# A change to a kernel

A Trainium2 kernel in raw Bass. Each change is traced through the code before it is run; then its result is given, and at the end why.

## The inputs

From the reference program:

~~~python
D_MODEL = 1024
BATCH = 1
SEQ = 256
DEPTH = 2
N_A_LAYERS = max(1, DEPTH // 2)
N_B_LAYERS = DEPTH - N_A_LAYERS
D_RNN = 1536
N_RNN_BLOCKS = 16
RNN_BLOCK = D_RNN // N_RNN_BLOCKS
CONV_WIDTH = 4
RGLRU_C = 8.0
D_FF = -(-8 * D_MODEL // (3 * 256)) * 256
N_HEADS = 16
N_KV_GROUPS = 4
HEADS_PER_GROUP = N_HEADS // N_KV_GROUPS
D_QK = 96
D_V = 64
ROPE_DIMS = D_QK // 4
ROPE_THETA = 500000.0
CMP_BLOCK = 32
CMP_STRIDE = 16
CMP_HIDDEN = 256
SEL_BLOCK = 64
SEL_TOPK = 8
WINDOW = 512
Q_BLOCK = 128
N_BRANCH = 3
EPS = 1e-6
DEPTH_2 = 1
CHUNK = 64
N_PREV_CHUNKS = 8
BAND = (N_PREV_CHUNKS + 1) * CHUNK
HEAD_DIM = 64
H_A = 8
H_B = 4
V_DIM_B = 2 * HEAD_DIM
W_A = H_A * HEAD_DIM
QK_B = H_B * 2 * HEAD_DIM
W_B = H_B * V_DIM_B
REL_CLIP = 128
N_REL = 2 * REL_CLIP + 1
ROT_DIM = HEAD_DIM // 4
D_FF_2 = 4 * D_MODEL
LN_EPS = 1e-5
RMS_EPS = 1e-5
NEG_INF = -1e30
DEEPNORM_ALPHA = (2.0 * DEPTH_2) ** 0.25
DEEPNORM_BETA = (8.0 * DEPTH_2) ** -0.25
N_GATES = 2
def setup_inputs(seed=0):
    out = dict(first_inputs(seed))
    for name, value in second_inputs(seed + 1).items():
        if name != "x":
            out[name + "_2"] = value
    return out
def setup_inputs(seed=0):
    import zlib
    import numpy as np
    out = dict(_drawn_inputs(seed))
    spreads = {}
    factors = {'norm_g': 3.971,
     'a_conv_b': 3.758,
     'a_b_ra': 8.0,
     'a_b_ix': 8.0,
     'kv_norm_g': 8.0,
     'cmp_pos_k': 8.0,
     'cmp_pos_v': 12.178,
     'b_gate_bias': 52.41,
     'b_gate_2': 6.33,
     'rel_bias_2': 2.995,
     'lambda_q1_2': 8.0,
     'lambda_k1_2': 8.0,
     'lambda_q2_2': 46.568,
     'lambda_k2_2': 36.936,
     'subln_g_2': 5.672,
     'ln1_b_2': 2.708,
     'ln2_b_2': 2.798}
    for name, (base, spread) in spreads.items():
        noise = np.random.default_rng([zlib.crc32(name.encode()), seed]).standard_normal(out[name].shape)
        drawn = base * np.exp(spread * noise) if base else spread * noise
        out[name] = __import__('jax').numpy.asarray(drawn.astype(out[name].dtype))
    for name, factor in factors.items():
        out[name] = (out[name] * factor).astype(out[name].dtype)
    return out
~~~

## The kernel

This version passes the check below. Parts that the changes do not touch are left out, as marked.

~~~python
from contextlib import ExitStack
import numpy as np
import concourse.bass as bass
from concourse import mybir
from concourse.alu_op_type import AluOpType as ALU
ACT = mybir.ActivationFunctionType
AX_X = mybir.AxisListType.X
F32 = mybir.dt.float32
F32R = mybir.dt.float32r
BF16 = mybir.dt.bfloat16
I32 = mybir.dt.int32
P = 128
S = 256
NT = S // P
D = 1024
KD = D // P
# ... lines 17 to 19 left out
RB = 96
# ... lines 21 to 26 left out
H1, G1, DQK, DV = 16, 4, 96, 64
ROT1 = 24
# ... lines 29 to 34 stand in the diff
LAM_INIT = 0.2
EPS2 = 1e-5
# ... lines 37 to 40 left out
N_RAW, N_SPLIT = 4, 3
# ... lines 42 to 65 left out
SIGNALS = (
    "rounded", "low_done", "unit_used", "gates_zeroed",
    "half_set", "consts_cast", "added", "squared", "stat_done", "rstd_done", "zn_act", "zn_dve",
    "turned", "xt_hi", "xt_lo", "q_turned", "in_hi", "in_lo", "x2_hi", "x2_lo", "acc_done", "scaled", "spread", "rep",
    "rep_read",
    "zero_pad", "xb_made", "tap0", "conv", "ch_made", "xc_ready", "gelu", "gates_done", "sig_r", "sig_i", "gated",
# ... lines 72 to 78 stand in the diff
    "bias_masked", "angle", "sined", "rope2", "lam_sums", "lam_exp", "small_done", "x2_ready", "qk_made",
    "rot2", "pair_turned", "pair_dve", "scored2", "nmax2", "probs2", "mixed2", "p2_turned", "pT2", "valued2",
# ... lines 81 to 84 left out
def build(nc, a, out):
    with ExitStack() as top:
        def sb(name, shape, dt, stack=top):
            return stack.enter_context(nc.sbuf_tensor(name, shape, dt))
        def semaphore(name):
            return top.enter_context(nc.semaphore(name))
        sig = {name: semaphore(name) for name in SIGNALS}
# ... lines 92 to 95 left out
        s_gb1 = semaphore("gate_bias_landed")
# ... lines 97 to 118 left out
        rstd = sb("rstd", [P, 8], F32)
# ... lines 120 to 125 left out
        banks = [top.enter_context(nc.psum_tensor(f"bank{i}", [P, 512], F32)) for i in range(8)]
        ph = ExitStack()
# ... lines 128 to 134 left out
        yy = xb[:, :, 0:S]
# ... lines 136 to 142 stand in the diff
        w2v = sb("w2v", [P, 2, DV], F32, ph)
        pos_k = sb("pos_k", [DQK, CB], F32, ph)
        pos_v = sb("pos_v", [P, CB // 2], F32, ph)
# ... lines 146 to 157 stand in the diff
        pT = [sb(f"pT{i}", [P, 512], F32, ph) for i in range(NB1)]
        o1 = sb("o1", [P, NT, H1 * DV], F32, ph)
        nm1 = sb("nm1", [P, NT, H1, 2], F32, ph)
        dn1 = sb("dn1", [P, NT, H1, 2], F32, ph)
        rd1 = sb("rd1", [P, NT, H1, 2], F32, ph)
        ph.close()
        ph = ExitStack()
# ... lines 165 to 178 left out
        va = sb("va", [P, NT, WA], F32, p2)
        qb = zn[:, :, 0:WA]
        kb = zn[:, :, WA:2 * WA]
        vb = sb("vb", [P, NT, WA], F32, p2)
# ... lines 183 to 201 left out
        ident = c_("ident", P)
        work_f = flat(work[:, :, :])
        units, U = [], {}
        def add_w(key, src3):
            U[key] = len(units)
            units.append(("w", src3))
        def rows(w, k0, nk, c0, nc_):
            return w[k0 * P:(k0 + nk) * P, c0:c0 + nc_].rearrange("(k p) n -> p k n", p=P)
# ... lines 210 to 232 left out
        for s_ in range(4):
            for k0 in (0, 4):
                add_w(("kv", s_, k0 // 4), rows(a["kv_w"], k0, 4, 512 * s_, min(512, KV - 512 * s_)))
# ... lines 236 to 245 stand in the diff
        w_in2 = a["w_in_2"][0]
        for s_, c0 in ((7, 2 * WA), (8, 3 * WA), (9, 4 * WA), (10, 5 * WA)):
            if s_ == 8:
                for u in range(4):
                    add_w(("qa", u), rows(w_in2, 0, KD, 256 * u, 256))
            for k0 in (0, 4):
                add_w(("slab2", s_, k0 // 4), rows(w_in2, k0, 4, c0, 512))
        for u in range(8):
            add_w(("gates2", u), rows(w_in2, 0, KD, 6 * WA + 256 * u, 256))
        for c0 in range(2):
# ... lines 256 to 261 left out
        def gate_pieces(g, slot):
            base, first = (0, 256, 640), (0, 0, P)
            res = []
            for m, w in enumerate((a["a_w_ra"], a["a_w_ix"])):
                for b in range(GRP):
                    r0 = RB * b
                    while r0 < RB * (b + 1):
# ... lines 269 to 273 left out
                        r0 = r1
            return res
        def pair_pieces(what, slot):
            w, k0, c0, n = what
# ... lines 278 to 282 left out
        def width(u):
            kind, src = units[u]
            if kind == "gates":
                return 1792, P
            return (UNIT, P) if kind == "pair" else (src.shape[1] * src.shape[2], src.shape[0])
        raw_at, at = {}, [0] * N_RAW
        for u in range(NU):
# ... lines 290 to 296 stand in the diff
                    U[("down", 2, 15)]]
        def acc_wait(i, b):
            return (sig["acc_done"], 3 * i + b + 1) if b < 3 else (sig["unit_used"], ACC_LAST[i] + 1)
        tiles = {(0, 0): 0, (0, 1): 1, (1, 0): 2, (1, 1): 3, (1, 2): 4, (2, 1): 5, (2, 2): 6}
        rnn_uses = [(kind, n, j) for kind, n in order0 for j in range(3 if kind == "g" else 1)]
        rnn_place = {use: x_ for x_, use in enumerate(rnn_uses)}
# ... lines 303 to 314 left out
        for i in range(NS1 + 4):
# ... lines 316 to 320 left out
            if i >= 4 and steps[i - 4][2] == 3:
                t, g, _ = steps[i - 4]
# ... lines 323 to 359 left out
        def sync_program(sp):
# ... lines 361 to 363 left out
            for u, (kind, src) in enumerate(units):
# ... lines 365 to 375 left out
                else:
                    p_, k_, n_ = src.shape
# ... lines 378 to 385 left out
        def gpsimd_program(pool):
# ... lines 387 to 408 left out
            pool.dma_start(gb[:, :], a["gate_bias"][0:1, :].to_broadcast([P, 3 * H1])).then_inc(s_gb1, 16)
            pool.dma_start(w2k[:, :, :], a["cmp_w2_k"].rearrange("(m p) n -> p m n", p=P)).then_inc(s_w2, 16)
            pool.dma_start(w2v[:, :, :], a["cmp_w2_v"].rearrange("(m p) n -> p m n", p=P)).then_inc(s_w2, 16)
# ... lines 412 to 423 stand in the diff
            pool.dma_start(pos_i[:, :], a["positions"]).then_inc(s_b2, 16)
            for i, nm in enumerate(("lambda_q1_2", "lambda_k1_2", "lambda_q2_2", "lambda_k2_2")):
                pool.dma_start(lamv[:, i, :], a[nm][0:1, :].to_broadcast([P, HD])).then_inc(s_b2, 16)
            pool.dma_start(subg[:, :], a["subln_g_2"][0:1, :].to_broadcast([P, 2 * HD])).then_inc(s_b2, 16)
# ... lines 428 to 440 left out
        def tensor_program(pe):
            def mm(out_, lhs, rhs, start, stop):
                return pe.matmul(out_, lhs, rhs, start=start, stop=stop, skip_group_check=True)
            def tr(out_, x, n=P):
                return pe.transpose(out_, x, ident[0:n, 0:n])
            def take(key):
                u = U[key]
                pe.wait_ge(sig["low_done"], u + 1)
                return whi[u % N_SPLIT], wlo[u % N_SPLIT]
            def three(out_, stat_, mov, cols_s, cols_m, start, stop):
                (sh, sl), (mh_, ml_) = stat_, mov
                mm(out_, cols_s(sh), cols_m(mh_), start, False)
                mm(out_, cols_s(sh), cols_m(ml_), False, False)
                return mm(out_, cols_s(sl), cols_m(mh_), False, stop)
# ... lines 455 to 612 left out
            def project_pieces(s_, key, xh, xl, w, banks_, waits, after=None, aside=None):
                for hf in range(2):
                    hi, lo = take((*key, hf))
                    for t, bk in enumerate(banks_):
                        if hf == 0:
                            for wait in waits[t]:
                                pe.wait_ge(*wait)
                        m = piece(banks[bk][:, 0:w], t, hf, hi, lo, xh, xl, w, after, aside)
                        if t == 1:
                            m.then_inc(sig["unit_used"], 1)
                        elif hf == 1:
                            m.then_inc(sig["slab_t0"], 1)
                        yield
            def slab_done(s_):
                return [(sig["slab_act"], s_ + 1)], [(sig["slab_dve"], s_ + 1)]
            def kv_slab(s_):
                waits = {0: ([], []), 1: ([], [(sig["added"], 8)]), 2: slab_done(0),
                         3: ([(sig["x2_lo"], 8)], [(sig["x2_lo"], 8)])}[s_]
                for _ in project_pieces(s_, ("kv", s_), xth, xtl, min(512, KV - 512 * s_), SLAB_BANKS[s_], waits,
                                        1 if s_ == 0 else None, opening(1, 1) if s_ == 0 else None):
                    pass
            def keys_T(off, n_out, waits, bks, twice=False):
                for g, bk in zip((0, 2), bks):
                    for wait in waits[g // 2]:
                        pe.wait_ge(*wait)
                    dh = n_out // 2 if twice else n_out
# ... lines 639 to 654 stand in the diff
            hidT = work_f[:, 2 * CH:2 * CH + 4 * G1 * NC].rearrange("p (x h c) -> p x h c", x=2, h=2)
            vcs = [kv[:, x_, 0:2 * 4 * DV].rearrange("p (g j v) -> p g j v", g=2, j=4) for x_ in range(NT)]
            pc = work_f[:, 1024:2048].rearrange("p (t h c) -> p t h c", t=NT, h=H1)
            pcT = work_f[:, 0:1024].rearrange("p (t g s) -> p t g s", t=NT, g=G1)
            def hidden(n):
# ... lines 660 to 679 left out
                m.then_inc(sig["unit_used"], 1)
            def hidden_T(x_):
                bk = 2 + x_
                pe.wait_ge(sig["hid"], x_ + 1)
                for h_ in range(2):
# ... lines 685 to 692 stand in the diff
                next(q_parts)
                next(q_parts)
            def heads_T(t, g, bank, signal):
                for j in range(4):
                    h = 4 * g + j
# ... lines 698 to 706 stand in the diff
            def scores_c(g, slots):
                for t, slot in enumerate(slots):
                    if g == 0:
                        pe.wait_ge(sig["kc"], 1)
# ... lines 711 to 733 left out
            m.then_inc(sig["kc_made"], 1)
            load_c(0, (0, 2), [(sig["keys_act"], 4), (sig["hidT"], 1)])
            q_unit()
            hidden(5)
            scores_c(0, (0, 1))
# ... lines 739 to 761 stand in the diff
                    load_c(2, (7, 0), [b7_before[("c", 2)], (sig["headsc_dve"], 2)])
# ... lines 763 to 785 left out
            def load_group(k):
                t, g, _ = steps[4 * k]
# ... lines 788 to 794 stand in the diff
                t, g, j = steps[i]
                k, nk, bk, slot = i // 4, P * (t + 1), s_bank[i % 3], (i // 4) % 4
# ... lines 797 to 800 left out
                elif i == 2:
                    pe.wait_ge(sig["slab_act"], 7)
# ... lines 803 to 811 left out
            def weights_T(i):
                t, g, j = steps[i]
                bk = t_bank[i % 2]
                if i >= 2:
                    pe.wait_ge(sig["pT_dve"] if i % 2 else sig["pT_act"], i // 2)
# ... lines 817 to 823 stand in the diff
                m.then_inc(sig["p_turned"], 1)
            def values1(i):
                t, g, j = steps[i]
                k = i // 4
                bk = k % 2
# ... lines 829 to 854 left out
            for t in range(NT):
                pe.wait_ge(sig["o_added"], max(o_at[(t, g)] for g in range(G1)))
                for k in range(KD):
# ... lines 858 to 860 left out
                    if t == NT - 1:
                        m.then_inc(sig["turned"], 1)
            for u4 in range(4):
                hi, lo = take(("w_o", u4))
                if u4 == 0:
                    pe.wait_ge(sig["xt_lo"], 2 * KD)
                accumulate(2, hi, lo, xth, xtl, 2 * u4, u4 == 0, u4 == 3,
                           (lambda: turn_quarter(2, 2, 0)) if u4 == 3 else None)
            ffn(1, FF1, 2, 2, lambda: turn_quarter(3, 3, 0))
            def slab2(s_):
                if s_ == 7:
                    return project_pieces(s_, ("slab2", s_), xth, xtl, 512, (4, 5), ([], []), 3, opening(3, 3))
                waits = slab_done(s_ - 1) if s_ > 8 else ([(sig["qk_made"], 1)], [(sig["qk_made"], 2)])
                return project_pieces(s_, ("slab2", s_), xth, xtl, 512, (2, 3), waits)
            for _ in slab2(7):
                pass
            for u4 in range(4):
                hi, lo = take(("qa", u4))
                project_T(hi, lo, QK_BANK[u4], xth, xtl).then_inc(sig["unit_used"], 1)
                if u4 == 0:
                    pe.wait_ge(sig["half_set"], 2)
                    pe.wait_ge(sig["spread"], 1)
                    mm(banks[0][:, 0:S], ones[:, :], rot_tmp[:, 0, 0:S], True, True).then_inc(sig["rep"], 1)
            def pair_T(src, pair, n):
                if n == 0:
                    pe.wait_ge(sig["qk_made"], 4)
# ... lines 887 to 889 left out
                for j in range(2):
                    for t in range(NT):
                        h = 2 * pair + j
                        m = tr(banks[7][:, S * j + P * t:S * j + P * (t + 1)], src[:, t, P * h:P * (h + 1)])
                m.then_inc(sig["pair_turned"], 1)
            def slabs_b():
                yield from slab2(8)
                for n_, _ in enumerate(slab2(9)):
                    if n_ < 2:
                        pair_T(qb, n_, n_)
                    yield
                for n_, _ in enumerate(slab2(10)):
                    if n_ >= 2:
                        pair_T(kb, n_ - 2, n_)
                    yield
            def gates_b(c):
                u8, j = c // 2, c % 2
                hi, lo = take(("gates2", u8))
                bank = gate2_bank(c)
                if c == 0:
                    pe.wait_ge(sig["pair_dve"], 4)
                elif c < 3:
                    pe.wait_ge(sig["slab_act"] if c == 1 else sig["slab_dve"], 11)
                elif c in (7, 8):
                    pe.wait_ge(sig["ob_ready"], c - 6)
                else:
                    pe.wait_ge(sig["gate2_read"], c - 2)
                m = project_T(hi, lo, bank, xth, xtl, chunks=(j,), offs=(0,))
                m.then_inc(sig["unit_used"] if j else sig["gate2_done"], 1)
            def scores2(i):
                kind, h, t = steps2[i]
                nk = P * (t + 1)
                if kind == "a":
                    bk = s2_banks(i)[0]
                    if i == 0:
                        pe.wait_ge(sig["qk_made"], 4)
                    if i < 2:
                        pe.wait_ge(sig["slab_dve"] if i else sig["slab_act"], 8)
                    else:
                        pe.wait_ge(sig["probs2"], i - 1)
                    r0 = HD * (h % 2)
                    mm(banks[bk][:, 0:nk], qaT[r0:r0 + HD, h // 2, P * t:P * (t + 1)],
                       kaT[r0:r0 + HD, h // 2, 0:nk], True, True).then_inc(sig["scored2"], 1)
# ... lines 933 to 935 left out
                for s2 in range(2):
                    r0 = HD * s2
# ... lines 938 to 955 left out
            def values2(i):
                kind, h, t = steps2[i]
                pe.wait_ge(sig["pT2"], i + 1)
                v, w, b0 = (va, HD, 0) if kind == "a" else (vb, 2 * HD, 2)
                bk = b0 + t
                if i == 0:
                    pe.wait_ge(sig["slab_act"], 8)
                    pe.wait_ge(sig["slab_dve"], 8)
                if kind == "b" and h == 0:
                    pe.wait_ge(sig["gate2_read"], 5 + t)
                    pe.wait_ge(sig["slab_act"], 11)
                    pe.wait_ge(sig["slab_dve"], 11)
                for x_ in range(t + 1):
                    m = mm(banks[bk][:, w * h:w * (h + 1)], pT2[i % NB2][:, P * x_:P * (x_ + 1)],
                           v[:, x_, w * h:w * (h + 1)], x_ == 0, x_ == t)
                m.then_inc(sig["valued2"], 1)
# ... lines 972 to 1020 left out
        def scalar_program(act):
            own = Steps(sig["act_own"])
            split_next = [0]
            def fn(out_, x, func, bias=0.0, scale=1.0, accum=None):
                return act.activation(out_, x, func, bias=bias, scale=scale, accum_out=accum)
            def split_ahead(key, beyond=2):
                while split_next[0] <= min(U[key] + beyond, NU - 1):
                    u = split_next[0]
                    split_next[0] += 1
                    n, np_ = width(u)
                    act.wait_ge(raw_landed[u % N_RAW], raw_at[u])
                    if u >= N_SPLIT:
                        act.wait_ge(sig["unit_used"], u - N_SPLIT + 1)
                    act.copy(whi[u % N_SPLIT][0:np_, 0:n], raw[u % N_RAW][0:np_, 0:n]).then_inc(sig["rounded"], 1)
# ... lines 1035 to 1235 left out
            def keys_T(n_, dst, n_out, bk):
                act.wait_ge(sig["keys_turned"], 2 * n_ + 1)
                act.copy(dst, banks[bk][0:n_out, :].rearrange("p (g s) -> p g s", g=2)).then_inc(sig["keys_act"], 1)
# ... lines 1239 to 1242 left out
            hid = work_f[0:G1 * NC, 0:2 * CH].rearrange("p (x n) -> p x n", x=2)
# ... lines 1244 to 1258 left out
            def hidden(n):
                split_ahead(("hid", n))
                if n in (3, 5):
                    x_ = n // 2 - 1
                    act.wait_ge(sig["unit_used"], U[("hid", n)] + 1)
                    act.wait_ge(sig["bv_split"], 2)
                    fn(hid[:, x_, :], banks[2 + x_][0:G1 * NC, 0:CH], ACT.Gelu_apprx_tanh).then_inc(sig["hid"], 1)
            def q_unit(c):
                s_, hf = c // 2, c % 2
                split_ahead(("q", s_, hf))
                if hf:
# ... lines 1270 to 1276 stand in the diff
                if g >= 2:
                    act.wait_ge(sig["scored_c"], 2 * g)
                act.copy(qT[slot][:, :, :],
                         banks[bank][0:DQK, :].rearrange("p (h s) -> p h s", h=4)).then_inc(sig["headsc_act"], 1)
# ... lines 1281 to 1289 left out
            q_unit(3)
            hidden(4)
            load_c(0, 2, 1)
# ... lines 1293 to 1300 stand in the diff
                if r in (0, 2):
                    load_c(2 + r // 2, 0, 3)
                elif r == 6:
                    act.wait_ge(sig["pc_shift"], 1)
                    fn(pcv, pcv, ACT.Exp).then_inc(sig["pc_exp"], 1)
# ... lines 1306 to 1368 left out
            def slab2(s_, dst, scale):
                split_ahead(("slab2", s_, 0))
                yield
                yield
                split_ahead(("slab2", s_, 1))
                act.wait_ge(sig["slab_t0"], s_ + 1)
                act.wait_ge(sig["scaled"], 2)
                fn(dst[:, 0, :], banks[SLAB2_BANKS[s_][0]][:, :], ACT.Copy, scale=scale).then_inc(sig["slab_act"], 1)
                yield
                yield
            for _ in slab2(7, va, rstd[:, 0:1]):
                pass
            for u4 in range(4):
                split_ahead(("qa", u4))
                if u4 == 0:
                    act.wait_ge(sig["rep"], 1)
                    act.copy(rep[:, :], banks[0][:, 0:S]).then_inc(sig["rep_read"], 1)
            def slabs_b():
                yield from slab2(8, qb, rstd[:, 2:3])
                yield from slab2(9, kb, rstd[:, 0:1])
                yield from slab2(10, vb, rstd[:, 0:1])
            def gates_b(c):
                u8, j = c // 2, c % 2
                if j == 0:
                    split_ahead(("gates2", u8))
                act.wait_ge(sig["gate2_read"], c + 1)
                fn(gT[:, c, :], gT[:, c, :], ACT.Sigmoid, bias=v_("bgate", c)).then_inc(sig["gate2_sig"], 1)
            def softmax2(i):
# ... lines 1397 to 1405 left out
                c0 = HA + 2 * h
# ... lines 1407 to 1456 left out
        def vector_program(dve):
# ... lines 1458 to 1461 left out
            def ts(out_, x, s1, s2, op0, op1=ALU.bypass):
                return dve.tensor_scalar(out_, x, s1, s2, op0, op1)
            def stt(out_, x, s, y, op0, op1):
                return dve.scalar_tensor_tensor(out_, x, s, y, op0, op1)
            def split_ahead(key, beyond=2):
                while split_next[0] <= min(U[key] + beyond, NU - 1):
                    u = split_next[0]
                    split_next[0] += 1
                    n, np_ = width(u)
                    r, h, l = raw[u % N_RAW][0:np_], whi[u % N_SPLIT][0:np_], wlo[u % N_SPLIT][0:np_]
                    dve.wait_ge(sig["rounded"], u + 1)
                    tt(l[:, 0:n], r[:, 0:n], h[:, 0:n].bitcast(F32), ALU.subtract).then_inc(sig["low_done"], 1)
# ... lines 1474 to 1564 left out
            dve.tensor_copy(ident_b[:, :], c_("ident", P)).then_inc(sig["consts_cast"], 1)
# ... lines 1566 to 1680 left out
            def keys_T(n_, dst, n_out, bk):
                dve.wait_ge(sig["keys_turned"], 2 * n_ + 2)
                dve.tensor_copy(dst, banks[bk][0:n_out, :].rearrange("p (g s) -> p g s",
                                                                     g=2)).then_inc(sig["keys_dve"], 1)
# ... lines 1685 to 1702 left out
            kview = lambda o: kv[:, :, o:o + G1 * DQK].rearrange("p t (g d) -> p t g d", g=G1)
            hidT = work_f[:, 2 * CH:2 * CH + 4 * G1 * NC].rearrange("p (x h c) -> p x h c", x=2, h=2)
# ... lines 1705 to 1711 stand in the diff
            sum_k = work_f[0:DQK, 0:n_k].rearrange("p (l g c) -> p g c l", g=G1, c=NC)
            kl = kcmpT.rearrange("p g (c l) -> p g c l", l=CS)
            dve.wait_ge(sig["keys_act"], 1)
            dve.wait_ge(sig["keys_dve"], 1)
# ... lines 1716 to 1727 left out
            sum_v = work_f[:, 0:n_v].rearrange("p (k g c) -> p g c k", g=G1, c=NC)
# ... lines 1729 to 1732 left out
            for odd in range(2):
                ps_ = slice(DV * odd, DV * odd + DV)
# ... lines 1735 to 1740 left out
            for i in range(2):
                dve.wait_ge(sig["bv_round"], i + 1)
                tt(flat(htl[i][:, :, :])[:, 0:half_v], work_f[:, half_v * i:half_v * (i + 1)],
                   flat(hth[i][:, :, :])[:, 0:half_v].bitcast(F32), ALU.subtract).then_inc(sig["bv_split"], 1)
            dve.wait_ge(sig["slab_act"], 2)
            dve.wait_ge(sig["slab_dve"], 2)
            rope(kview(off_ks), G1, ROT1, tc1, ts1).then_inc(sig["rope_done"], 1)
            kv_slab(3)
            dve.wait_ge(sig["slab_act"], 4)
            dve.wait_ge(sig["slab_dve"], 4)
            dve.wait_ge(sig["rope_done"], 1)
# ... lines 1752 to 1760 stand in the diff
                if hf:
# ... lines 1762 to 1768 stand in the diff
                if g >= 2:
# ... lines 1770 to 1774 left out
                dve.wait_ge(sig["rope_done"], 2)
# ... lines 1776 to 1790 left out
            dve.wait_ge(sig["kc_made"], 1)
            dve.tensor_copy(kcT[:, :], banks[1][0:DQK, 0:G1 * NC]).then_inc(sig["kc"], 1)
            load_c(0, 0, 0)
            q_unit(4)
            split_ahead(("hid", 5))
# ... lines 1796 to 1817 stand in the diff
                [P, NT, H1, NC])
            nmax, den, wgt = scl[:, 0], scl[:, 1], scl[:, 2]
            wide = lambda x: x[:, :, :, None].to_broadcast([P, NT, H1, NC])
# ... lines 1821 to 1895 left out
            def values1(i):
# ... lines 1897 to 1905 left out
                src = banks[(i // 4) % 2][:, :].rearrange("p (h b v) -> p h b v", h=4, b=2)
# ... lines 1907 to 1981 left out
            tt(rot_tmp[:, 0, 0:S].rearrange("p (t q) -> p t q", t=NT), ident[:, None, :].to_broadcast([P, NT, P]),
               rstd[:, 0:NT, None].to_broadcast([P, NT, P]), ALU.mult).then_inc(sig["spread"], 1)
            def slab2(s_, dst, scale):
                split_ahead(("slab2", s_, 0))
                yield
                yield
                split_ahead(("slab2", s_, 1))
                yield
                dve.wait_ge(sig["unit_used"], U[("slab2", s_, 1)] + 1)
                dve.wait_ge(sig["scaled"], 2)
                ts(dst[:, 1, :], banks[SLAB2_BANKS[s_][1]][:, :], scale, None, ALU.mult).then_inc(sig["slab_dve"], 1)
                yield
            for _ in slab2(7, va, rstd[:, 1:2]):
                pass
            for u4 in range(4):
                split_ahead(("qa", u4))
                if u4 == 0:
# ... lines 1999 to 2006 left out
                stt(dst[:, pair, :], banks[QK_BANK[u4]][:, :].rearrange("p (c s) -> p c s", c=2),
                    (RS, 1.0)[u4 // 2], rep[:, None, :].to_broadcast([P, 2, S]), ALU.mult,
                    ALU.mult).then_inc(sig["qk_made"], 1)
# ... lines 2010 to 2012 left out
                                banks[7][:, :].rearrange("p (h s) -> p h s", h=2)).then_inc(sig["pair_dve"], 1)
            def rotated(s_, x):
                dve.wait_ge(sig["slab_act"], s_ + 1)
                dve.wait_ge(sig["slab_dve"], s_ + 1)
                if s_ == 8:
                    dve.wait_ge(sig["q_rot"], 4)
                    dve.wait_ge(sig["rope2"], 1)
                else:
                    dve.wait_ge(sig["rot2"], 1)
                rope(x.rearrange("p t (h d) -> p t h d", h=8), 8, ROT2, rope_c2, rope_s2).then_inc(sig["rot2"], 1)
            def slabs_b():
                yield from slab2(8, qb, rstd[:, 3:4])
                rotated(8, qb)
                for n_, _ in enumerate(slab2(9, kb, rstd[:, 1:2])):
                    if n_ < 2:
                        pair_T(qbT, n_, n_)
                    yield
                rotated(9, kb)
                for n_, _ in enumerate(slab2(10, vb, rstd[:, 1:2])):
                    if n_ >= 2:
                        pair_T(kbT, n_ - 2, n_)
                    yield
            def gates_b(c):
# ... lines 2036 to 2039 left out
                else:
                    dve.wait_ge(sig["unit_used"], U[("gates2", u8)] + 1)
                tt(gT[:, c, :], banks[gate2_bank(c)][:, 0:S], rep[:, :], ALU.mult).then_inc(sig["gate2_read"], 1)
            def softmax2(i):
# ... lines 2044 to 2054 left out
                c0 = HA + 2 * h
# ... lines 2056 to 2068 left out
            def values2(i):
                kind, h, t = steps2[i]
                if kind == "a" and h == HA - 1:
                    bk = t
# ... lines 2073 to 2218 left out
~~~

## The check

Each version is built for the chip and then run in the instruction-level simulator with its race detector on. The run must end, and the outputs must be finite and agree with the reference within bounds. A version can fail by a data race, a semaphore race, a deadlock, NaN or inf, wrong values, a read of memory that it has not written, or a refusal by the build. The simulator fills memory that was never written with NaN and refuses most reads of bytes that still belong to an earlier tile. The race detector takes semaphore waits and drains, with what follows from them, as order. Queue order serves between TensorE's matmuls and transposes, except in the row-tile case below; on another engine it does not order a compute instruction's write after an earlier compute instruction's read, whatever the distance. It also counts as data races, when nothing orders them, two engines on one PSUM bank and 32-partition quadrant, reads included; two matmuls from different row tiles of one tiling mode into one bank and quadrant; and two Pool instructions in which different Q7 cores both read or both write the same 16 partitions, the cores being counted from each operand's start partition. A wait on an engine's compute instruction covers its earlier compute instructions. Most reads of SBUF or PSUM bytes last written under another tensor's name are refused, padding included.

## Change 1, to the kernel above

~~~diff
--- before.py
+++ after.py
@@ -29,6 +29,7 @@
 KV = 3 * G1 * (DQK + DV)
 CB, CS, CH = 32, 16, 256
 NC = (S - CB) // CS + 1
+QW = (H1 * DQK + 3 * H1) // 4
 HA, HB, HD = 8, 4, 64
 WA = HA * HD
 ROT2 = 16
@@ -72,7 +73,7 @@
     "lam_log", "decay", "exps", "sq_in", "sqrts", "scanned", "made", "p_round", "p_ready",
     "gate_up", "act_gate", "h_made", "h_turned", "h_round", "h_split",
     "slab_t0", "slab_act", "slab_dve", "keys_turned", "keys_act", "keys_dve", "sum_k", "bk_round", "bk_split",
-    "sum_v", "bv_round", "bv_split", "rope_done", "vc_zero", "pc_zero", "hid", "hid_turned", "hidT", "kc_made", "kc",
+    "sum_v", "bv_round", "bv_split", "rope_done", "vc_zero", "pc_zero", "v_twice", "hT_zero", "hid", "hid_turned", "hidT", "kc_made", "kc",
     "headsc_turned", "headsc_act", "headsc_dve", "q_rot", "scored_c", "g1_sum", "vc_made", "vc", "gates1",
     "heads_turned", "heads_act", "heads_dve", "scored", "nmax", "probs", "p_turned", "pT_act", "pT_dve", "valued",
     "pc_masked", "pc_shift", "pc_exp", "pc_done", "pc_turned", "pcT", "valued_c", "o_added",
@@ -136,7 +137,7 @@
         ph.close()
         ph = ExitStack()
         kv = sb("kv", [P, NT, KV], F32, ph)
-        q = sb("q", [P, NT, H1 * DQK], F32, ph)
+        q = sb("q", [P, NT, 4 * QW], F32, ph)
         gb = sb("gb", [P, 3 * H1], F32, ph)
         gt = sb("gt", [P, NT, 3 * H1], F32, ph)
         w2k = sb("w2k", [P, 2, DQK], F32, ph)
@@ -146,12 +147,16 @@
         kT = sb("kT", [DQK, G1, 2, S], F32, ph)
         kcT = sb("kcT", [DQK, G1 * NC], F32, ph)
         qT = [sb(f"qT{i}", [DQK, 4, P], F32, ph) for i in range(4)]
+        v_twice = q[:, :, :].rearrange("p t n -> p (t n)")[:, 2 * G1 * S:3 * G1 * S].rearrange("p (t n) -> p t n", t=NT)
         scl = sb("scl", [P, 8, NT, H1], F32, ph)
         q2 = ExitStack()
         x2h = sb("x2h", [P, KD, S], F32R, q2)
         x2l = sb("x2l", [P, KD, S], F32R, q2)
-        bkh = sb("bkh", [DQK, CB, G1 * NC], F32R, q2)
-        bkl = sb("bkl", [DQK, CB, G1 * NC], F32R, q2)
+        q3 = ExitStack()
+        bkh = sb("bkh", [DQK, CB, G1 * NC], F32R, q3)
+        bkl = sb("bkl", [DQK, CB, G1 * NC], F32R, q3)
+        q3.close()
+        hidT4 = sb("hidT4", [P, 2, G1, 4, 32], F32, q2)
         q2.close()
         NB1 = 4
         pb = [sb(f"pb{i}", [P, 512], F32, ph) for i in range(NB1)]
@@ -236,10 +241,10 @@
         cmp_w = [a["cmp_w1_k"][l0 * DQK:(l0 + 8) * DQK, :].rearrange("(l d) n -> d l n", d=DQK)
                  for l0 in range(0, CB, 8)]
         cmp_w += [rows(a["cmp_w1_v"], k0, 8, 0, CH) for k0 in (0, 8)]
-        for c, src in enumerate(cmp_w):
-            add_w(("hid", c), src)
-            add_w(("q", c // 2, c % 2), rows(a["b_w_q"][0], 4 * (c % 2), 4, 512 * (c // 2), 512))
-        add_w(("gates1",), rows(a["b_w_q"][0], 0, KD, H1 * DQK, 3 * H1))
+        for c in range(8):
+            if c < 6:
+                add_w(("hid", c), cmp_w[c])
+            add_w(("q", c // 2, c % 2), rows(a["b_w_q"][0], 4 * (c % 2), 4, QW * (c // 2), QW))
         for u in range(4):
             add_w(("w_o", u), rows(a["b_w_o"][0], 2 * u, 2, 0, D))
         ffn_units(1, a["ffn_w_gu"][1], a["ffn_w_down"][1], FF1, True)
@@ -290,7 +295,7 @@
             at[u % N_RAW] += 16 * n_pieces(u)
             raw_at[u] = at[u % N_RAW]
         BANK_ORDER = (4, 5, 6, 7, 0, 1, 2, 3)
-        SLAB_BANKS = ((4, 5), (2, 3), (4, 5), (6, 7), (4, 5), (6, 7), (4, 5))
+        SLAB_BANKS = ((4, 5), (2, 3), (4, 5), (6, 7), (4, 5), (6, 7), (4, 5), (6, 7))
         QK_BANK = (2, 3, 6, 7)
         SLAB2_BANKS = {7: (4, 5), 8: (2, 3), 9: (2, 3), 10: (2, 3)}
         ACC_LAST = [U[("rnn_out", 5)], U[("down", 0, 10)], U[("w_o", 3)], U[("down", 1, 10)], U[("mix", 3)],
@@ -412,12 +417,20 @@
             pool.dma_start(pos_k[:, :], a["pos_k"]).then_inc(s_w2, 16)
             pool.dma_start(pos_v[:, :], a["pos_v"]).then_inc(s_w2, 16)
             root(3)
+            pool.wait_ge(sig["slab_act"], 2)
+            pool.wait_ge(sig["slab_dve"], 2)
+            for t in range(NT):
+                pool.tensor_copy(v_twice[:, t, :].rearrange("p (g r v) -> p g r v", g=G1, r=2),
+                                 kv[:, t, G1 * DQK:G1 * (DQK + DV)].rearrange("p (g v) -> p g v", g=G1)[:, :, None, :]
+                                 .to_broadcast([P, G1, 2, DV])).then_inc(sig["v_twice"], 1)
             pool.wait_ge(sig["keys_act"], 2)
             pool.wait_ge(sig["keys_dve"], 2)
             pool.memset(kv[:, :, 0:2 * 4 * DV], 0.0).then_inc(sig["vc_zero"], 1)
             pc = work_f[:, 1024:2048].rearrange("p (t h c) -> p t h c", t=NT, h=H1)
             pool.wait_ge(sig["bv_split"], 2)
             pool.memset(pc[:, :, :, NC:32], 0.0).then_inc(sig["pc_zero"], 1)
+            pool.wait_ge(sig["unit_used"], U[("hid", 3)] + 1)
+            pool.memset(hidT4[:, :, :, :, NC:32], 0.0).then_inc(sig["hT_zero"], 1)
             root(4)
             pool.wait_ge(sig["added"], 12)
             pool.dma_start(bc[:, 0, :], a["final_g"][None, :].to_broadcast([P, D])).then_inc(s_fg, 16)
@@ -639,16 +652,15 @@
                     for j in range(2):
                         for t in range(NT):
                             src = kv[:, t, off + (g + j) * dh:off + (g + j + 1) * dh]
-                            at = lambda r0: banks[bk][r0:r0 + dh, S * j + P * t:S * j + P * (t + 1)]
-                            m = tr(at(0), src)
                             if twice:
-                                m = mm(at(dh), src, ident, True, True)
+                                src = v_twice[:, t, n_out * (g + j):n_out * (g + j + 1)]
+                            m = tr(banks[bk][0:n_out, S * j + P * t:S * j + P * (t + 1)], src)
                     m.then_inc(sig["keys_turned"], 1)
             kv_slab(0)
             kv_slab(1)
             keys_T(0, DQK, [[(sig["x2_lo"], 12), (sig["slab_act"], 1), (sig["slab_dve"], 1)], [(sig["x2_lo"], 16)]], (0, 1))
             kv_slab(2)
-            keys_T(G1 * DQK, P, [[(sig["keys_act"], 1), (sig["slab_act"], 2), (sig["slab_dve"], 2)], [(sig["keys_dve"], 1)]],
+            keys_T(G1 * DQK, P, [[(sig["keys_act"], 1), (sig["v_twice"], 2)], [(sig["keys_dve"], 1)]],
                    (0, 1), twice=True)
             kv_slab(3)
             hid = work_f[0:G1 * NC, 0:2 * CH].rearrange("p (x n) -> p x n", x=2)
@@ -685,8 +697,8 @@
                     m = tr(banks[bk][:, G1 * NC * h_:G1 * NC * (h_ + 1)], hid[:, x_, P * h_:P * (h_ + 1)], n=G1 * NC)
                 m.then_inc(sig["hid_turned"], 1)
             def q_all():
-                for s_ in range(3):
-                    yield from project_pieces(4 + s_, ("q", s_), x2h, x2l, 512, SLAB_BANKS[4 + s_],
+                for s_ in range(4):
+                    yield from project_pieces(4 + s_, ("q", s_), x2h, x2l, QW, SLAB_BANKS[4 + s_],
                                               slab_done(2 + s_))
             q_parts = q_all()
             def q_unit():
@@ -698,9 +710,8 @@
                     m = tr(banks[bank][0:DQK, P * j:P * (j + 1)], q[:, t, DQK * h:DQK * (h + 1)])
                 m.then_inc(signal, 1)
             def load_c(g, bks, waits):
-                s_ = (0, 1, 2, 2)[g]
-                pe.wait_ge(sig["slab_act"], 5 + s_)
-                pe.wait_ge(sig["slab_dve"], 5 + s_)
+                pe.wait_ge(sig["slab_act"], 5 + g)
+                pe.wait_ge(sig["slab_dve"], 5 + g)
                 for t in range(NT):
                     pe.wait_ge(*waits[t])
                     heads_T(t, g, bks[t], sig["headsc_turned"])
@@ -739,23 +750,15 @@
             load_c(1, (0, 2), [(sig["headsc_dve"], 1), (sig["headsc_act"], 1)])
             q_unit()
             hidden_T(1)
-            hi, lo = take(("gates1",))
-            wg = [x[:, 0:KD * 3 * H1].rearrange("p (k n) -> p k n", n=3 * H1) for x in (hi, lo)]
-            pe.wait_ge(sig["slab_act"], 6)
-            for t in range(NT):
-                for k in range(KD):
-                    m = three(banks[6][:, 3 * H1 * t:3 * H1 * (t + 1)], (x2h, x2l), wg,
-                              lambda x: x[:, k, P * t:P * (t + 1)], lambda w: w[:, k, :], k == 0, k == KD - 1)
-            m.then_inc(sig["unit_used"], 1)
+            q_unit()
             pe.wait_ge(sig["headsc_act"], 2)
             pe.wait_ge(sig["hidT"], 2)
-            for p4 in range(4):
-                ps_ = slice(32 * p4, 32 * p4 + NC)
-                for g in range(G1):
-                    for h_ in range(2):
-                        m = mm(banks[2][ps_, DV * g:DV * (g + 1)], hidT[:, 1, h_, NC * g:NC * (g + 1)], w2v[:, h_, :],
-                               h_ == 0, h_ == 1)
-                m.then_inc(sig["vc_made"], 1)
+            for g in range(G1):
+                for h_ in range(2):
+                    m = mm(banks[2][:, DV * g:DV * (g + 1)], hidT4[:, h_, g, :, :].rearrange("p r c -> p (r c)"),
+                           w2v[:, h_, :], h_ == 0, h_ == 1)
+            m.then_inc(sig["vc_made"], 1)
+            q_unit()
             scores_c(1, (2, 3))
             def rest(r):
                 if r == 0:
@@ -788,7 +791,7 @@
                 if k:
                     pe.wait_ge(*b7_before[("group", k)])
                 else:
-                    pe.wait_ge(sig["slab_dve"], 6)
+                    pe.wait_ge(sig["slab_dve"], 8)
                 pe.wait_ge(sig["q_rot"], g + 1)
                 heads_T(t, g, q_bank, sig["heads_turned"])
             def scores(i):
@@ -817,7 +820,7 @@
                 elif i == 0:
                     pe.wait_ge(sig["slab_dve"], 7)
                 else:
-                    pe.wait_ge(sig["g1_sum"], 1)
+                    pe.wait_ge(sig["slab_act"], 8)
                 pe.wait_ge(sig["probs"], i + 1)
                 for x_ in range(2 * (t + 1)):
                     m = tr(banks[bk][:, P * x_:P * (x_ + 1)], pb[i % NB1][:, P * x_:P * (x_ + 1)])
@@ -1270,7 +1273,7 @@
                     act.wait_ge(sig["slab_t0"], 5 + s_)
                     act.wait_ge(sig["bv_split"], 2)
                     act.wait_ge(sig["scaled"], 1)
-                    fn(q[:, 0, 512 * s_:512 * s_ + 512], banks[SLAB_BANKS[4 + s_][0]][:, :], ACT.Copy,
+                    fn(q[:, 0, QW * s_:QW * (s_ + 1)], banks[SLAB_BANKS[4 + s_][0]][:, 0:QW], ACT.Copy,
                        scale=rstd[:, 2:3]).then_inc(sig["slab_act"], 1)
             def load_c(g, bank, slot):
                 act.wait_ge(sig["headsc_turned"], 2 * g + 2)
@@ -1293,8 +1296,8 @@
             q_unit(4)
             hidden(5)
             load_c(1, 2, 3)
-            q_unit(5)
-            split_ahead(("gates1",))
+            for c in (5, 6, 7):
+                q_unit(c)
             act.wait_ge(sig["g1_sum"], 1)
             fn(gt[:, :, :], gt[:, :, :], ACT.Sigmoid).then_inc(sig["gates1"], 1)
             def rest(r):
@@ -1705,7 +1708,7 @@
             vcs = [kv[:, x_, 0:2 * 4 * DV].rearrange("p (g j v) -> p g j v", g=2, j=4) for x_ in range(NT)]
             pc = work_f[:, 1024:2048].rearrange("p (t h c) -> p t h c", t=NT, h=H1)
             pcv = pc[:, :, :, 0:NC]
-            q4 = q[:, :, :].rearrange("p t (h d) -> p t h d", h=H1)
+            q4 = q[:, :, 0:H1 * DQK].rearrange("p t (h d) -> p t h d", h=H1)
             kv_slab(0)
             kv_slab(1)
             keys_T(0, kcmpT[:, 2:4, :], DQK, 1)
@@ -1752,9 +1755,16 @@
             rope(kview(off_kw), G1, ROT1, tc1, ts1).then_inc(sig["rope_done"], 1)
             def hidden_T(x_):
                 dve.wait_ge(sig["hid_turned"], x_ + 1)
-                dve.tensor_copy(hidT[:, x_, :, :],
-                                banks[2 + x_][:, 0:2 * G1 * NC].rearrange("p (h c) -> p h c",
-                                                                          h=2)).then_inc(sig["hidT"], 1)
+                turned = banks[2 + x_][:, 0:2 * G1 * NC]
+                if x_ == 0:
+                    m = dve.tensor_copy(hidT[:, 0, :, :], turned.rearrange("p (h c) -> p h c", h=2))
+                else:
+                    dve.wait_ge(sig["hT_zero"], 1)
+                    src = turned.rearrange("p (h g c) -> p h g c", h=2, g=G1)
+                    for h_ in range(2):
+                        m = dve.tensor_copy(hidT4[:, h_, :, :, 0:NC],
+                                            src[:, h_, :, None, :].to_broadcast([P, G1, 4, NC]))
+                m.then_inc(sig["hidT"], 1)
             def q_unit(c):
                 s_, hf = c // 2, c % 2
                 split_ahead(("q", s_, hf))
@@ -1762,7 +1772,7 @@
                     dve.wait_ge(sig["unit_used"], U[("q", s_, 1)] + 1)
                     dve.wait_ge(sig["bv_split"], 2)
                     dve.wait_ge(sig["scaled"], 1)
-                    ts(q[:, 1, 512 * s_:512 * s_ + 512], banks[SLAB_BANKS[4 + s_][1]][:, :], rstd[:, 3:4], None,
+                    ts(q[:, 1, QW * s_:QW * (s_ + 1)], banks[SLAB_BANKS[4 + s_][1]][:, 0:QW], rstd[:, 3:4], None,
                        ALU.mult).then_inc(sig["slab_dve"], 1)
             def load_c(g, bank, slot):
                 dve.wait_ge(sig["headsc_turned"], 2 * g + 1)
@@ -1796,22 +1806,21 @@
             load_c(1, 0, 2)
             q_unit(5)
             hidden_T(1)
-            split_ahead(("gates1",))
-            dve.wait_ge(sig["unit_used"], U[("gates1",)] + 1)
-            dve.wait_ge(s_gb1, 16)
-            for t in range(NT):
-                m = stt(gt[:, t, :], banks[6][:, 3 * H1 * t:3 * H1 * (t + 1)], rstd[:, t:t + 1], gb[:, :], ALU.mult,
-                        ALU.add)
-            m.then_inc(sig["g1_sum"], 1)
+            q_unit(6)
+            dve.wait_ge(sig["vc_made"], 1)
+            dve.wait_ge(sig["vc_zero"], 1)
             for p4 in range(4):
                 ps_ = slice(32 * p4, 32 * p4 + NC)
-                dve.wait_ge(sig["vc_made"], p4 + 1)
-                if p4 == 0:
-                    dve.wait_ge(sig["vc_zero"], 1)
                 for x_ in range(NT):
                     dve.tensor_copy(vcs[x_][ps_, :, p4, :],
                                     banks[2][ps_, 2 * DV * x_:2 * DV * (x_ + 1)].rearrange("p (g v) -> p g v", g=2)
                                     ).then_inc(sig["vc"], 1)
+            q_unit(7)
+            dve.wait_ge(s_gb1, 16)
+            dve.wait_ge(sig["slab_act"], 8)
+            dve.wait_ge(sig["slab_dve"], 8)
+            stt(gt[:, :, :], q[:, :, H1 * DQK:4 * QW], float(DQK ** 0.5),
+                gb[:, None, :].to_broadcast([P, NT, 3 * H1]), ALU.mult, ALU.add).then_inc(sig["g1_sum"], 1)
             gview = gt[:, :, :].rearrange("p t (h b) -> p t h b", b=3)
             sc = banks[sc_bank][:, 0:NT * H1 * NC].rearrange("p (t h c) -> p t h c", t=NT, h=H1)
             mk = lambda name: c_(name, NT * NC).rearrange("p (t c) -> p t c", t=NT)[:, :, None, :].to_broadcast(
~~~

### Trace

1. Hunks, in order.
- `QW` = (1536+48)/4 = 396. Semaphores `v_twice` and `hT_zero` are added.
- `q` widens to [P, 2, 1584]. `v_twice` is a view of `q` at flat columns 2048..3071.
- `bkh`/`bkl` move to `q3`, and `hidT4` [P,2,4,4,32] takes their bytes.
- Units become six `hid` and eight `q` of width 396; `gates1` goes.
- `SLAB_BANKS` gains (6,7) as index 7.
- Pool gains two copies and one memset with their waits.
- `keys_T` transposes `v_twice`.
- `q_all` runs four slabs. `load_c` waits 5+g.
- PE drops the gate matmuls and makes vc in one pass over `hidT4`.
- The waits on banks 6 and 7 change in `load_group` and `weights_T`.
- ACT and DVE: q copies of 396, `q_unit` up to 7, `hidden_T(1)` to `hidT4`, gates from `q`, vc copies.

2. Duplicated values: are the bytes right? kv columns 384..639 lie in slabs 0 and 1, and Pool waits `slab_act` 2 and `slab_dve` 2. The output index is 128g+64r+v. `src` takes 128(g+j)..+128, so the transpose leaves v on partitions 0..63 and again on 64..127, as before. Each `v_twice` copy adds 1 and PE waits 2.

3. Pool's later `memset(kv[:, :, 0:2 * 4 * DV])` writes what its own copies read. Queue order would not serve. It waits `keys_act` 2, which follows `keys_turned`, which follows PE's `v_twice` 2, so the copies are complete. That chain orders it.

4. DVE's q writes on row 1 cover flat 1584+396s, so s=1 (1980..2375) enters `v_twice`. DVE has waited `keys_turned` 4 in `keys_T(1)` by then. ACT writes only flat 0..1583. The place of `kcmpT` is left out; nothing is concluded about it.

5. `hidT4`: columns 0..14 come from DVE and 15..31 from Pool, for all h, g and r, so every byte is written under its own name. Pool's memset waits for `unit_used` of ("hid",3), the last of the four key weight units that read `bkh`/`bkl`. DVE waits `hT_zero`. The size, 4096 bytes, fits within the 15360 of the pair. `o1` later covers it, and DVE waits `vc_made` 1 first. The `q` growth of 384 bytes has no total to check against.

6. vc: the stationary operand is [128,128] with rows 32p+c, so the output partitions 32p4..32p4+14 are what DVE reads. Starts at 0, 32, 64 and 96 are legal for these 15 partitions. Bank 2 was released by `headsc_act` 2.

7. q slabs: widths are 396 and units 4*396 = 1584 elements. Head groups end at columns 384, 768, 1152 and 1536; slabs end at 396, 792, 1188 and 1584. So group g needs slabs 0..g, and `load_c` waits 5+g. Banks: index 7 waits `slab_done(5)`, which last used (6,7). Bank 7 is freed by `slab_dve` 8 in `load_group(0)`, bank 6 by `slab_act` 8 in `weights_T`.

8. Is there a deadlock around units 6 and 7? ACT `q_unit(6)` splits ("w_o",0), which needs q(2,1) used; PE does that before `hidden_T(1)`. ACT `q_unit(7)` needs q(3,0) used, which PE runs before the vc matmuls. DVE waits `vc_made` after `q_unit(6)`; PE needs only `hidT` 2 and `headsc_act` 2. It runs on.

9. Gates: q columns 1536..1583 carry the rstd[:,2:3] scale in row 0 and rstd[:,3:4] in row 1. The factor sqrt(96) presumably undoes 96^-0.5; the line that sets rstd[:,2:3] is not shown. DVE waits `slab_act` 8 and `slab_dve` 8, so both rows are present.

10. What else counts on the slab semaphores? Before the change `slab_t0`, `slab_act` and `slab_dve` received 4 kv + 3 q = 7 increments, and then `slab2(7)` gave the eighth. Now there are 4+4 = 8 before `slab2(7)`. The printed `slab2` code is unchanged: ACT does `act.wait_ge(sig["slab_t0"], s_ + 1)`. For s_=7 that is 8, already met by q slab 3. The slab's own signal is the ninth.

11. Could another wait hold ACT at s_=7? `split_ahead(("slab2", 7, 1))` reaches unit U+2, whose wait is `unit_used` ≥ U(slab2,7,1), meaning only half 0 has been used. The half-1 matmuls for t=0 into bank 4 are not covered. `scaled` 2 comes from a line that is left out, so this slab might be held by it.

12. Slab 8 has no such cover. ACT waits `slab_t0` 9, met by slab2(7). `split_ahead(("slab2", 8, 1))` asks at most that slab 8 half 0 be used, and `scaled` 2 is old. PE then issues `piece(banks[2]...)` for hf=1, t=0 while ACT may run `fn(dst[:, 0, :], banks[2])`. PE's increment for this piece is the tenth, which ACT does not await. TensorE writing and ScalarE reading one bank and the same quadrants with nothing between them is a collision, as the Trainium skill's PSUM page states; the values could be half sums too.

13. Other consumers slip by one too. PE for slab 9 waits `slab_done(8)` = 9 on both, met by slab2(7), so that wait by itself no longer keeps bank 2 or 3 from being rewritten while slab 8 is being read. `rotated(8, qb)` waits `slab_act` 9, met before ACT writes qb row 0. `values2` waits `slab_act` 8 for `va`, met before `va` is written. DVE's own slab copy waits `unit_used` and stays right.

14. Does this show as a hang or a semaphore race instead? Every count overshoots, so no wait starves. Each semaphore is incremented by one engine in order, so the same increment meets a given wait. What is missing is order between memory accesses.

15. Weighing: the first half of the change (steps 2 to 9) closes where its lines are printed. The off-by-one in the slab numbering of the second block is certain by slab2(8), perhaps already at slab2(7). Wrong values might follow, but the detector should meet the unordered PSUM accesses first. The forecast is a data race between PE's half-1 matmul and ACT's copy of the same bank.

Verdict before the run: it fails with a data race (chance of passing: 4 in 100).

### Result

The version failed with a data race.

~~~text
PsumBankConflict: PSUM bank conflict (core 0): Activation READ(bank4) and the earlier PE WRITE(bank4) both use PSUM bank 4, partitions 0-31, and nothing orders them: the earlier instruction is PE instruction #3730 and engine Activation is only synchronized with PE instructions through #3718.
Prior Instruction I-8517 :  PE Matmult wait:S[in_lo]>=60 out=[dt.float32@bank4_set:[[512, 128], [1, 512]]] in=[dt.float32r@whi1_set+1536:[[2048, 128], [1, 512]], dt.float32r@xtl_set+1792:[[2048, 128], [1, 128]]] start_tensor_calc=False stop_tensor_calc=True tile_size=(128, 128) tile_position=(0, 0)  update:S[slab_t0]++1
Current Instruction I-1704 : ACT Activation wait:S[scaled]>=2 out=[dt.float32@va_set:[[1024, 128], [1, 512]]] in=[dt.float32@bank4_set:[[512, 128], [1, 512]], 0, dt.float32@rstd_set:[[8, 128], [1, 1]], 0] func=ActivationFunctionType.Copy  update:S[slab_act]++1
~~~

## Trying a fix

Steps 10 and 11 found it: PE #3730 (I-8517) writes bank4 with `slab_t0`++; ACT I-1704, copying to `va`, is ordered only through #3718. The fourth q slab shifts the second block's counts, so its printed consumers on all three slab semaphores must each wait one higher.

~~~diff
--- before.py
+++ after.py
@@ -874,5 +874,5 @@
                 if s_ == 7:
                     return project_pieces(s_, ("slab2", s_), xth, xtl, 512, (4, 5), ([], []), 3, opening(3, 3))
-                waits = slab_done(s_ - 1) if s_ > 8 else ([(sig["qk_made"], 1)], [(sig["qk_made"], 2)])
+                waits = slab_done(s_) if s_ > 8 else ([(sig["qk_made"], 1)], [(sig["qk_made"], 2)])
                 return project_pieces(s_, ("slab2", s_), xth, xtl, 512, (2, 3), waits)
             for _ in slab2(7):
@@ -913,5 +913,5 @@
                     pe.wait_ge(sig["pair_dve"], 4)
                 elif c < 3:
-                    pe.wait_ge(sig["slab_act"] if c == 1 else sig["slab_dve"], 11)
+                    pe.wait_ge(sig["slab_act"] if c == 1 else sig["slab_dve"], 12)
                 elif c in (7, 8):
                     pe.wait_ge(sig["ob_ready"], c - 6)
@@ -928,5 +928,5 @@
                         pe.wait_ge(sig["qk_made"], 4)
                     if i < 2:
-                        pe.wait_ge(sig["slab_dve"] if i else sig["slab_act"], 8)
+                        pe.wait_ge(sig["slab_dve"] if i else sig["slab_act"], 9)
                     else:
                         pe.wait_ge(sig["probs2"], i - 1)
@@ -963,10 +963,10 @@
                 bk = b0 + t
                 if i == 0:
-                    pe.wait_ge(sig["slab_act"], 8)
-                    pe.wait_ge(sig["slab_dve"], 8)
+                    pe.wait_ge(sig["slab_act"], 9)
+                    pe.wait_ge(sig["slab_dve"], 9)
                 if kind == "b" and h == 0:
                     pe.wait_ge(sig["gate2_read"], 5 + t)
-                    pe.wait_ge(sig["slab_act"], 11)
-                    pe.wait_ge(sig["slab_dve"], 11)
+                    pe.wait_ge(sig["slab_act"], 12)
+                    pe.wait_ge(sig["slab_dve"], 12)
                 for x_ in range(t + 1):
                     m = mm(banks[bk][:, w * h:w * (h + 1)], pT2[i % NB2][:, P * x_:P * (x_ + 1)],
@@ -1375,5 +1375,5 @@
                 yield
                 split_ahead(("slab2", s_, 1))
-                act.wait_ge(sig["slab_t0"], s_ + 1)
+                act.wait_ge(sig["slab_t0"], s_ + 2)
                 act.wait_ge(sig["scaled"], 2)
                 fn(dst[:, 0, :], banks[SLAB2_BANKS[s_][0]][:, :], ACT.Copy, scale=scale).then_inc(sig["slab_act"], 1)
@@ -2022,6 +2022,6 @@
                                 banks[7][:, :].rearrange("p (h s) -> p h s", h=2)).then_inc(sig["pair_dve"], 1)
             def rotated(s_, x):
-                dve.wait_ge(sig["slab_act"], s_ + 1)
-                dve.wait_ge(sig["slab_dve"], s_ + 1)
+                dve.wait_ge(sig["slab_act"], s_ + 2)
+                dve.wait_ge(sig["slab_dve"], s_ + 2)
                 if s_ == 8:
                     dve.wait_ge(sig["q_rot"], 4)
~~~

Slabs 7 to 10 of the second block now raise each slab count to 9 to 12, and every printed consumer waits for exactly its own slab again. Each wait keeps the meaning it had before the change, so no new deadlock is expected. The risk is a left-out line that still uses an old count, or a later fault of the change hidden so far; the first block ran without a report, which speaks for a pass. Chance of passing: 85 in 100.

The patched version passed the check.

The pass confirms that the raised thresholds remove the race and that the rest of the change holds with them; the patched version was not run on a chip. It cures the fault and keeps the change whole. The hunks were not tested singly. "must each wait one higher" claims too much: in `scores2` the `slab_dve` wait is already covered by `qk_made` >= 4, signalled by DVE after its slab 7 copy.

## Why change 1 failed

A threshold guards a buffer by itself only if it is at least the count reached by the increment it stands for. Before the change seven increments preceded `slab2(7)`, so `s_ + 1` named the slab's own signal. The rule is in the code's counts; the Trainium skill's PSUM page says that TensorE writing and ScalarE reading one bank and quadrant at once raises `PSUM_COLLISION` with wrong data. A chip is exposed to that, or to half-finished sums.

The trace in hindsight. Steps 10 and 11 decide the case and hold. Step 11 left `scaled` >= 2 open because the line that raises it is left out; the message settles it, since the conflict occurs with that wait in place, one slab before the one that step 12 held certain. Step 13's counts for `qb`, `va` and bank reuse recount correctly, but it leaves out the same slip in `scores2` and in `gates_b`, which the patched version also raises. Step 9's `rstd` scale rested on "presumably"; the patched version keeps that factor and passes, which bears it out within the check's bounds.

To carry over. When a change adds a producer round to a semaphore that counts across phases, recount every later threshold, including those built from a slab number such as `s_ + 1` and literal ones, and compare each with the increment of the slab it guards.
